# A change to a kernel

A Trainium2 kernel in Tile. Each change is traced through the code before it is run; then its result is given, and at the end why.

## The inputs

From the reference program:

~~~python
D_MODEL = 2048
BATCH = 1
SEQ = 256
DEPTH = 1
N_HEADS = 16
HEAD_DIM = D_MODEL // N_HEADS
N_KV_GROUPS = 4
GROUP_SIZE = N_HEADS // N_KV_GROUPS
Q_DIM = N_HEADS * HEAD_DIM
KV_DIM = N_KV_GROUPS * HEAD_DIM
CMP_LEN = 32
CMP_STRIDE = 16
SEL_BLOCK = 64
SEL_TOPN = 16
WINDOW = 512
Q_BLOCK = 64
SSM_CH = D_MODEL
SSM_GROUP = 16
SSM_NGROUPS = SSM_CH // SSM_GROUP
SSM_STATE = 64
DT_MIN = 1e-3
DT_MAX = 1e-1
D_FF = 4 * D_MODEL
EPS = 1e-6
NEG = -1e30
BIG = 1e6
PROJ_WIDTHS = [Q_DIM, KV_DIM, KV_DIM, KV_DIM, KV_DIM, KV_DIM, KV_DIM,
               3 * N_HEADS, SSM_CH, 2 * D_MODEL]
PROJ_COLS = sum(PROJ_WIDTHS)
PROJ_SPLITS = [int(v) for v in np.cumsum(PROJ_WIDTHS)[:-1]]
kernel_name = "hybrid_nsa_s5_gated_block"
~~~

The reference program's inputs, by name, type and shape:

~~~text
x: float32 [1, 256, 2048]
c: float32 [1, 2048]
w_ada: float32 [1, 2048, 12288]
b_ada: float32 [1, 12288]
g_mix: float32 [1, 2048]
w_in: float32 [1, 2048, 11312]
w_ck1: float32 [1, 32, 128, 128]
w_ck2: float32 [1, 128, 128]
pe_ck: float32 [1, 32, 128]
w_cv1: float32 [1, 32, 128, 128]
w_cv2: float32 [1, 128, 128]
pe_cv: float32 [1, 32, 128]
a_re: float32 [1, 128, 64]
a_im: float32 [1, 128, 64]
log_dt: float32 [1, 128]
b_re: float32 [1, 128, 64, 16]
b_im: float32 [1, 128, 64, 16]
c_re: float32 [1, 128, 16, 64]
c_im: float32 [1, 128, 16, 64]
d_skip: float32 [1, 2048]
w_glu: float32 [1, 2048, 2048]
b_glu: float32 [1, 2048]
w_out: float32 [1, 2048, 2048]
g_mlp: float32 [1, 2048]
w_up: float32 [1, 2048, 8192]
w_down: float32 [1, 8192, 2048]
g_final: float32 [2048]
~~~

## The kernel

This version passes the check below. Parts that the changes do not touch are left out, as marked.

~~~python
from contextlib import ExitStack
import numpy as np
import concourse.bass as bass
import concourse.tile as tile
from concourse import mybir
from concourse._compat import with_exitstack
FT = mybir.dt.float32
FR = mybir.dt.float32r
I32 = mybir.dt.int32
AF = mybir.ActivationFunctionType
OP = mybir.AluOpType
AX = mybir.AxisListType
D = 2048
SEQ = 256
NH = 16
HD = 128
EPS = 1e-6
MAGIC = 12582912.0
C_Q, C_KC, C_KS, C_VS, C_KW, C_VW, C_GT, C_SSM, C_GA, C_GB = (
    0, 2048, 3072, 3584, 4096, 4608, 5120, 5168, 7216, 9264)
# ... lines 21 to 27 stand in the diff
AS0, AS1 = 2, 13
FIN_GAP = 2
LD0, LD1, P10, P11, P1N, IDLE = 8, 12, 12, 8, 69, 3
J_P1, J_P1C = 1, 0
# ... lines 32 to 37 stand in the diff
STK = 0
XL, XO = 1, 0
YL = 3
NORM = 1
TB0, TB1 = 4, 20
CY = (1, 2, 1)
LD2, PB, P1A = 52, 40, 38
CL0, CL1 = -30, -5
W_GB, W_GLU, W_OUT = (2, 16), (6, 10), (8, 0)
SQD = 2
YS = 6
VA, VB, VC = 2, 8, 10
KX = 20
IDLE2 = 2
KY = 0
CHUNKS = [(0, 2), (2, 4), (4, 8), (8, 12), (12, 16)]
LEAD, TAIL = 1, 3
PASS = (2, 3, 0, 1)
def constants():
    m = np.zeros((128, 464), np.float32)
    m[:, 0:128] = np.eye(128, dtype=np.float32)
    causal = np.where(np.arange(128)[None, :] <= np.arange(128)[:, None], 0.0, -1e30)
    end = np.arange(16) * 16 + 31
    ok0 = (end[None, :] <= np.arange(128)[:, None]) & (np.arange(16) < 15)[None, :]
    ok1 = (end[None, :] <= 128 + np.arange(128)[:, None]) & (np.arange(16) < 15)[None, :]
    m[:, 128:144] = np.where(ok0, 0.0, -1e30)
    m[:, 144:272] = causal
    m[:, 272:400] = causal
    m[:, 400:416] = np.where(ok1, 0.0, -1e30)
    m[:, 416:432] = ok0
    m[:, 432:448] = ok1
    m[0::32, 448] = 1.0
    m[:, 449] = 1.0
    return m
@with_exitstack
def block_kernel(ctx, tc, cst_in, x, c, w_ada, b_ada, g_mix, w_in, w_ck2, pe_ck,
                 w_cv2, pe_cv, a_re, a_im, log_dt, b_re, b_im, c_re, c_im, d_skip,
                 w_glu, b_glu, w_out, g_mlp, w_up, w_down, g_final,
                 l_ada1, l_ada2, l_ck1, l_cv1, l_gate, l_keys, l_vals, out):
    nc = tc.nc
    V, A, PE = nc.vector, nc.scalar, nc.tensor
    cp = ctx.enter_context(tc.tile_pool(name="const", bufs=1))
    rp = ctx.enter_context(tc.tile_pool(name="regions", bufs=1))
    wp = ctx.enter_context(tc.tile_pool(name="weights", bufs=1))
    sp = ctx.enter_context(tc.tile_pool(name="staging", bufs=1))
    pp_ = ctx.enter_context(tc.tile_pool(name="psum", bufs=1, space=bass.MemoryType.PSUM))
    dp = ctx.enter_context(tc.tile_pool(name="scratch", bufs=1, space=bass.MemoryType.DRAM))
    def bank(tag):
        return pp_.tile([128, 512], FT, tag=tag, name=tag)
    def pair_bank():
        return pp_.tile([128, 2, 512], FT, tag="T12", name="T12")
    def stage():
        return sp.tile([128, 512], FT, tag="st", name="st", bufs=ST)
    def big4():
        return sp.tile([128, 1024], FT, tag="s4", name="s4", bufs=2)
    def region(tag, n):
        return rp.tile([128, n], FT, tag=tag, name=tag)
    def scratch(name, shape):
        return dp.tile(shape, FT, tag=name, name=name)
    def fr(ap):
        return ap.bitcast(FR)
    def copy(out, in_, scale=1.0):
        A.activation(out=out, in_=in_, func=AF.Copy, scale=scale)
    def tt(out, a, b, op):
        V.tensor_tensor(out=out, in0=a, in1=b, op=op)
    def ts(out, a, s1, op1, s2=None, op2=None):
        if s2 is None:
            V.tensor_scalar(out=out, in0=a, scalar1=s1, scalar2=None, op0=op1)
        else:
            V.tensor_scalar(out=out, in0=a, scalar1=s1, scalar2=s2, op0=op1, op1=op2)
    def stt(out, a, s, b, op0, op1):
        V.scalar_tensor_tensor(out=out, in0=a, scalar=s, in1=b, op0=op0, op1=op1)
    def split(src, hi, lo):
        copy(hi, src)
        tt(lo, src, hi.bitcast(FT), OP.subtract)
    cst = cp.tile([128, 464], FT, name="cst")
    ident = cst[:, 0:128]
    m0 = cst[:, 128:400]
    m1c = cst[:, 400:416]
# ... lines 117 to 124 left out
    gmlp_c, bglu_c, dskip_c, gfin_c = (cols2[:, 16 * i:16 * i + 16] for i in range(4))
# ... lines 126 to 129 left out
    gt1_c, sh2_c, sc2_c, gt2_c = (ada2[:, 16 * i:16 * i + 16] for i in range(4))
    s2 = cp.tile([128, 16], FT, name="s2")
    hb = cp.tile([128, 16], FT, name="hb")
    rbc = cp.tile([128, 256], FT, name="rbc")
# ... lines 134 to 156 left out
    units = []
# ... lines 158 to 160 left out
    def defer(n, fn):
        later.setdefault(now[0] + n, []).append(fn)
# ... lines 163 to 168 left out
    class Unit:
# ... lines 170 to 176 left out
        def prep(self):
            if self.gemm:
                w = self.width
                self.hi = hi_tile()[:, :w]
                copy(self.hi, self.raw[:, :w])
# ... lines 182 to 188 left out
    def run_units(bgs):
        n = len(units)
# ... lines 191 to 197 left out
        gemms = np.cumsum([u.gemm for u in units])
# ... lines 199 to 201 left out
        for i, u in enumerate(units):
            now[0] = u.index = i
            while loaded < min(n, i + (RAW - 2 if at_least(i) else RAW)):
                units[loaded].load()
                loaded += 1
            u.prep()
# ... lines 208 to 241 left out
    def gemm_pass(src, col0, kts, ncol, k_first, k_last, xs, banks, finish, xprep=None, halves=None,
# ... lines 243 to 254 left out
        def run(u, kt0):
# ... lines 256 to 261 left out
            for j in range(ncol // 128):
                o = made["b"][j // 2][:, (j % 2) * 256:(j % 2) * 256 + 256]
                for w, k0 in held:
                    for t in range(per):
                        kt = k0 + t
                        xh, xl = w.xs if w.xprep else (xs[0][:, kt, :], xs[1][:, kt, :])
                        at = slice(t * ncol + j * 128, t * ncol + j * 128 + 128)
                        first, last = kt == kts[0], kt == kts[-1]
# ... lines 270 to 272 left out
                        PE.matmul(out=o, lhsT=w.lo[:, at], rhs=xh, start=False, stop=last, skip_group_check=True)
# ... lines 274 to 282 left out
    def wide_pass(src, col0, pairs, finish):
        made, res = {}, []
        def run(u, k0):
            if k0 == 0:
                made["b"] = [bank(t) for t in BA]
            for j in range(4):
                o = made["b"][j]
                for t in range(2):
                    xp = pairs(k0 + t)
                    at = slice(512 * t + 128 * j, 512 * t + 128 * j + 128)
# ... lines 293 to 311 left out
    def ada1_units(ci):
# ... lines 313 to 315 left out
        for vi, off in enumerate((A_SC1, A_SH1)):
            hold = {}
            for c0 in range(0, w, 256):
                for t0 in range(0, 16, 4):
                    def run(u, t0=t0, c0=c0, vi=vi, hold=hold):
# ... lines 321 to 323 left out
                        if t0 == 12 and c0 + 256 == w:
                            st = stage()
                            copy(st[:, :w], hold["ps"][:, :w])
                            defer(1, lambda: ada1_cols(ci, vi, st))
                    res.append(Unit(four_k(off + k0 * 128 + c0, t0), run, gemm=False))
        return res
    def ada1_cols(ci, vi, st):
        k0, k1 = chunks[ci]
        n = k1 - k0
        ps = bank("T0" if vi == 0 else "T3")
        for j in range(n):
            PE.matmul(out=ps[:, j:j + 1], lhsT=st[:, j * 128:j * 128 + 128], rhs=sel, start=True, stop=True)
        if vi == 0:
            tt(s1[:, k0:k1], ps[:, :n], bada_c[:, 16 + k0:16 + k1], OP.add)
            stt(s1[:, k0:k1], s1[:, k0:k1], 1.0, gmix_c[:, k0:k1], OP.add, OP.mult)
        else:
            tt(sh1[:, k0:k1], ps[:, :n], bada_c[:, k0:k1], OP.add)
            for k in range(k0, k1, 2):
                defer(NORM * (k - k0) // 2, lambda k=k: norm_to(xT, s1, sh1, uh, ul, (k, k + 1)))
    def norm_to(src, s, sh, hi, lo, kts, row=rbc):
        t = {}
        for kt in kts:
# ... lines 346 to 348 left out
            stt(t[kt], src[:, kt, :], s[:, kt:kt + 1], row, OP.mult, OP.mult)
            A.activation(out=hi[:, kt, :], in_=t[kt], func=AF.Identity, bias=sh[:, kt:kt + 1], scale=1.0)
        for kt in kts:
            stt(lo[:, kt, :], t[kt], sh[:, kt:kt + 1], hi[:, kt, :].bitcast(FT), OP.add, OP.subtract)
# ... lines 353 to 395 left out
        ps = bank("A0")
# ... lines 397 to 400 left out
    def x_chain(xs, r2):
# ... lines 402 to 415 left out
        rms_row(bank("A0"))
        ps = bank("A1")
# ... lines 418 to 424 left out
    def rstd(o, ssum, t, rooted=False):
# ... lines 426 to 428 left out
        stt(t, o, -0.5, o, OP.mult, OP.mult)
        tt(t, t, ssum, OP.mult)
        stt(o, t, 1.5, o, OP.add, OP.mult)
    def v_exp(o, src, s):
# ... lines 433 to 436 left out
        stt(r, k, -0.693359375, r, OP.mult, OP.add)
        yield
        stt(r, k, 2.12194440e-4, r, OP.mult, OP.add)
# ... lines 440 to 476 left out
    def s5_prep():
# ... lines 478 to 490 left out
        stt(r, n, -1.5703125, ait, OP.mult, OP.add)
        stt(r, n, -4.837512969970703125e-4, r, OP.mult, OP.add)
        yield
        stt(r, n, -7.54978995489188216e-8, r, OP.mult, OP.add)
# ... lines 495 to 509 left out
        stt(co, r2, -0.5, co, OP.mult, OP.add)
# ... lines 511 to 515 left out
        stt(n, q, -4.0, n, OP.mult, OP.add)
# ... lines 517 to 566 left out
        stt(q2i, lr, 2.0, li, OP.mult, OP.mult)
# ... lines 568 to 582 left out
        ps = half()
# ... lines 584 to 680 left out
    def s5_lambda():
        dm = un["dm"]
        em = tmp.rearrange("p (r q n) -> p r q n", r=2, q=64)
        for qh in range(2):
            qs = slice(32 * qh, 32 * qh + 32)
# ... lines 686 to 771 left out
    def s5_outputs():
# ... lines 773 to 780 left out
        for ct in range(16):
# ... lines 782 to 787 left out
            for j in range(4):
                b = slice(32 * j, 32 * j + 32)
                PE.matmul(out=ps[b, 0:128], lhsT=k0[b, ct * 32:ct * 32 + 32], rhs=u[b, ct, 0, :],
                          start=True, stop=False, tile_position=(32 * j, 32 * j), skip_group_check=True)
            for r_ in range(2):
                for j in range(4):
                    b = slice(32 * j, 32 * j + 32)
                    PE.matmul(out=ps[b, 1:128], lhsT=cm[1][:, r_, 4 * ct + j, :], rhs=xt[:, r_, j, 0:127],
                              start=False, stop=r_ == 1, tile_position=(0, 32 * j), skip_group_check=True)
            for r_ in range(2):
                for j in range(4):
                    b = slice(32 * j, 32 * j + 32)
# ... lines 800 to 803 left out
            stt(st, uf, dskip_c[:, ct:ct + 1], ps[:, 0:256], OP.mult, OP.add)
# ... lines 805 to 810 left out
    def vs_units():
        made = {}
        def run(u, kt):
# ... lines 814 to 816 left out
            for t in range(2):
                xh, xl = uh[:, kt, t * 128:t * 128 + 128], ul[:, kt, t * 128:t * 128 + 128]
                for s in range(2):
                    o = made["b"][2 * t + s]
                    at = slice(512 * s, 512 * s + 512)
# ... lines 822 to 829 left out
    def gate_unit():
        def run(u):
# ... lines 832 to 846 left out
            defer(1, fin)
# ... lines 848 to 855 left out
    def proj_units(col0, dst, kt0, func, scale, wide):
# ... lines 857 to 859 left out
        for g in range(4):
            def finish(b, ps, g=g):
# ... lines 862 to 867 left out
                if b % 2:
# ... lines 869 to 872 left out
                    defer(1, rest)
            res += wide_pass(w_in[0], col0 + 512 * g, pairs, finish)
        return res
    def ada2_units(vec, half, tag):
        off = (A_GT1, A_SH2, A_SC2, A_GT2)[vec] + 1024 * half
        hold = {}
        def run(u, kt):
            if kt == 0:
                hold["a"] = big4()
                ts(hold["a"], u.raw, cond[:, 0:1], OP.mult)
            else:
                stt(hold["a"], u.raw, cond[:, kt:kt + 1], hold["a"], OP.mult, OP.add)
            if kt == 15:
                defer(FIN_GAP, fin1)
        def fin1():
            ps = bank(tag)
            for i in range(2):
                PE.matmul(out=ps[32 * i:32 * i + 32, :], lhsT=ones32, rhs=hold["a"][:, 512 * i:512 * i + 512],
                          start=True, stop=True, tile_position=(0, 32 * i))
            hold["s"] = stage()
            copy(hold["s"][0:64], ps[0:64, :])
            defer(FIN_GAP, fin2)
        def fin2():
            ps = bank(tag)
            for j in range(4):
                PE.transpose(ps[:, 64 * j:64 * j + 64], hold["s"][0:64, 128 * j:128 * j + 128], ident[0:64, 0:64])
            k0 = 16 * vec + 8 * half
            bk = 32 + 16 * vec + 8 * half
            tt(ada2[:, k0:k0 + 8].rearrange("p (h j) -> p h j", h=2),
               ps[:, 0:256].rearrange("p (j h n) -> p h j n", j=4, h=2)[:, :, :, 0],
               bada_c[:, bk:bk + 8].rearrange("p (h j) -> p h j", h=2), OP.add)
            if vec == 2 and half == 1:
                stt(s2, sc2_c, 1.0, gmlp_c, OP.add, OP.mult)
        return [Unit([(lambda r: r, w_ada[0, kt * 128:(kt + 1) * 128, off:off + 1024])],
                     lambda u, k=kt: run(u, k), gemm=False) for kt in range(16)]
    rows = {}
    def row_units():
        def place():
            r = region("RB1", 4096)
            rows["g"], rows["f"] = r[:, 0:2048], r[:, 2048:4096]
            nc.gpsimd.dma_start(out=rows["g"], in_=b_ada[:, A_GT2:A_GT2 + D].to_broadcast([128, D]))
            nc.gpsimd.dma_start(out=rows["f"], in_=g_final.rearrange("(o n) -> o n", o=1).to_broadcast([128, D]))
        def half_units(half):
            off = A_GT2 + 1024 * half
            hold = {}
            def run(u, kt):
                if kt == 0:
                    if half == 0:
                        place()
                    hold["a"] = big4()
                    ts(hold["a"], u.raw, cond[:, 0:1], OP.mult)
                else:
                    stt(hold["a"], u.raw, cond[:, kt:kt + 1], hold["a"], OP.mult, OP.add)
                if kt == 15:
                    defer(FIN_GAP, lambda: fin_(0))
            def fin_(i):
                ps = bank("T3")
                PE.matmul(out=ps, lhsT=ones, rhs=hold["a"][:, 512 * i:512 * i + 512], start=True, stop=True)
                o = rows["g"][:, 1024 * half + 512 * i:1024 * half + 512 * i + 512]
                tt(o, ps, o, OP.add)
                if i == 0:
                    defer(FIN_GAP, lambda: fin_(1))
            return [Unit([(lambda r: r, w_ada[0, kt * 128:(kt + 1) * 128, off:off + 1024])],
                         lambda u, k=kt: run(u, k), gemm=False) for kt in range(16)]
        return half_units(0) + half_units(1)
    def ada2_pe_units(vec, quarter):
        hold = {}
        def run(u, j, half):
            hold[half] = u.raw
            if half == 0:
                return
            if j == 0:
                hold["s"] = big4()[:, 0:512]
            ps = bank("T3")
            for kt in range(16):
                r = hold[kt // 8].rearrange("p (k n) -> p k n", k=8)
                q = 32 * (kt % 4)
                PE.matmul(out=ps[q:q + 32, 0:128], lhsT=cond[:, kt:kt + 1].to_broadcast([128, 32]),
                          rhs=r[:, kt % 8, :], start=kt < 4, stop=kt >= 12, tile_position=(0, q))
            copy(hold["s"][:, 128 * j:128 * j + 128], ps[:, 0:128])
            if j == 3:
                defer(1, fin)
        def fin():
            ps = bank("T3")
            for j in range(4):
                PE.transpose(ps[:, 128 * j:128 * j + 128], hold["s"][:, 128 * j:128 * j + 128], ident)
            k0 = 16 * vec + 4 * quarter
# ... lines 960 to 967 stand in the diff
    at = {}
    def attn_setup():
        r = region("RX", 16384)
        at["r"] = r
        at["q"] = r[:, 0:4096].rearrange("p (h t) -> p h t", h=16)
        at["v"] = r[:, 4096:6144].rearrange("p (t s n) -> p t s n", t=2, s=2)
        at["K"] = r[:, 6144:8256].rearrange("p (g n) -> p g n", g=4)
        at["m"] = r[:, 8256:12352].rearrange("p (h t) -> p h t", h=16)
        at["free"] = r[:, 12352:16384]
        for i, n in enumerate(("tA", "tB")):
            at[n] = region(f"RB{i}", 4096).rearrange("p (h t) -> p h t", h=16)
        nc.sync.dma_start(out=at["K"][:, :, 0:16], in_=d_kc.rearrange("p (g n) -> p g n", g=4))
        vc = cp.tile([128, 512], FT, tag="k0", name="vc")
        nc.sync.dma_start(out=vc[0:32], in_=d_vc)
        at["vc"] = vc.rearrange("p (g n) -> p g n", g=4)
        for g in range(4):
            hs_ = slice(4 * g, 4 * g + 4)
            nc.sync.dma_start(out=at["q"][:, hs_, :], in_=d_q[:, hs_, :])
            for s in range(2):
                nc.sync.dma_start(
                    out=at["K"][:, g, 16:528].rearrange("p (t s n) -> p t s n", t=2, s=2)[:, :, s, :],
                    in_=d_k[:, 4 * s + g, :].rearrange("p (t n) -> p t n", t=2))
            yield
            nc.sync.dma_start(out=at["v"][:, :, :, 128 * g:128 * g + 128], in_=d_v[:, :, :, 128 * g:128 * g + 128])
            nc.sync.dma_start(out=at["tA"][:, hs_, :], in_=d_g[:, hs_, :])
            yield
            yield
    def load_tb():
        for g in range(4):
            hs_ = slice(4 * g, 4 * g + 4)
            nc.sync.dma_start(out=at["tB"][:, hs_, :], in_=d_g[:, 16 + 4 * g:20 + 4 * g, :])
            yield
    cz = {}
    czr = part[3]
    def compress_setup():
        cz["w2"] = czr[:, 0:256]
        pe = czr[0:64, 256:384]
        nc.gpsimd.dma_start(out=pe[0:32], in_=pe_ck[0])
        nc.gpsimd.dma_start(out=pe[32:64], in_=pe_cv[0])
        nc.gpsimd.dma_start(out=cz["w2"][:, 0:128], in_=w_ck2[0])
        nc.gpsimd.dma_start(out=cz["w2"][:, 128:256], in_=w_cv2[0])
        yield
        ps = bank("T0")
        PE.transpose(ps[:, 0:64], pe, ident[0:64, 0:64])
        pet = czr[:, 384:448]
        V.tensor_copy(out=pet, in_=ps[:, 0:64])
        yield
        mv = rx[:, 0:3840].rearrange("p (s v o g n) -> p s v o g n", s=2, v=2, o=16, g=4)
        tk = part[2].rearrange("p (k t) -> p k t", k=8)
        for s in range(2):
            for v in range(2):
                pb = pet[:, 32 * s + 16 * v:32 * s + 16 * v + 16]
                for g in range(4):
                    tt(mv[:, s, v, :, g, :].rearrange("p o n -> p n o"),
                       tk[:, 4 * s + g, 16 * v:16 * v + 240].rearrange("p (n l) -> p n l", l=16),
                       pb.unsqueeze(1).to_broadcast([128, 15, 16]), OP.add)
                    if g % 2:
                        yield
        cz["t"] = mv
    def compress_units():
        hold = {}
        res = []
        for l0 in range(0, 32, 8):
            for s, w in enumerate((l_ck1, l_cv1)):
                def run(u, l0=l0, s=s):
                    hold[s] = u
                    if s == 0:
                        return
                    if l0 == 0:
                        hold["ps"] = bank("T0")
                    ps = hold["ps"]
                    for l in range(l0, l0 + 8):
                        for i in range(2):
                            wl = hold[i].raw.rearrange("p (l e) -> p l e", l=8)[:, l - l0, :]
                            v, o = l // 16, l % 16
                            xs_ = cz["t"][:, i, v, o].rearrange("p g n -> p (g n)")
                            PE.matmul(out=ps[64 * i:64 * i + 60, 0:128], lhsT=xs_, rhs=wl, start=l == 0, stop=l == 31,
                                      tile_position=(0, 64 * i), skip_group_check=True)
                    if l0 == 24:
                        fin1()
                res.append(Unit([(lambda r: r, w[l0 // 8])], run, gemm=False))
        def fin1():
# ... lines 1050 to 1056 left out
            defer(1, lambda: fin2(hid, hv))
        def fin2(hid, hv):
# ... lines 1059 to 1064 left out
            defer(1, lambda: fin3(ht, hv, kc))
# ... lines 1066 to 1078 left out
    def attention():
# ... lines 1080 to 1149 left out
        def values(h):
# ... lines 1151 to 1153 left out
            hd = slice(128 * g, 128 * g + 128)
# ... lines 1155 to 1159 left out
            stt(m[:, h, :], at["tA"][:, h, :], 1.0, ps[:, 0:256], OP.add, OP.mult)
        for h in range(NH + 1):
            if h < NH:
                scores(h)
            if h:
                turn1(h - 1)
                turn2(h - 1)
            if h < NH:
                exps(h)
            yield
            if h < NH:
                weigh(h)
            if h:
                values(h - 1)
            yield
    def glu_units():
        res = []
        ry = {}
        def xs_of(kt0):
            if "h" not in ry:
                ry["h"], ry["l"] = uh, ul
                ry["n"] = 0
            while ry["n"] < min(16, kt0 + 2):
                k = ry["n"]
                split(un["ys"][:, k, :], ry["h"][:, k, :], ry["l"][:, k, :])
                ry["n"] += 1
        un["split"] = xs_of
        class View:
            def __init__(self, key):
                self.key = key
            def __getitem__(self, i):
                xs_of(i[1] + YL)
                return ry[self.key][i]
        for g in range(4):
            def finish(b, ps, g=g):
                st = stage()
                ct = g * 4 + 2 * b
                for j in range(2):
                    A.activation(out=st[:, 256 * j:256 * j + 256], in_=ps[:, 256 * j:256 * j + 256], func=AF.Tanh,
                                 scale=0.5, bias=hb[:, ct + j:ct + j + 1])
                ys = un["ys"][:, ct:ct + 2, :].rearrange("p k t -> p (k t)")
                tb = at["tB"][:, ct:ct + 2, :].rearrange("p k t -> p (k t)")
                stt(st, st, 1.0, ys, OP.add, OP.mult)
                stt(tb, tb, 1.0, st, OP.add, OP.mult)
            us = gemm_pass(w_glu[0], 512 * g, list(range(16)), 512, True, True, (View("h"), View("l")), BA[:2], finish,
                           joint=J_GLU)
            res += us
        return res
    hs = {}
    def out_units():
        def slot(i):
            if "s" not in hs:
                hs["s"] = region("RB0", 4096)
            f = hs["s"]
            return fr(f[:, 512 * i:512 * i + 256]), fr(f[:, 512 * i + 256:512 * i + 512])
        res = []
        for g in range(2):
            made = {}
            def xprep(kt, g=g, made=made):
                for k in range(kt, min(16, kt + 1 + XO)):
                    if k not in made:
                        made[k] = hi, lo = slot(k % 8)
                        m2 = at["m"][:, k, :]
                        if g == 0:
                            stt(m2, at["tB"][:, k, :], 0.5, m2, OP.mult, OP.add)
                        copy(hi, m2, scale=0.5)
                        stt(lo, m2, 0.5, hi.bitcast(FT), OP.mult, OP.subtract)
                return made[kt]
            def finish(b, ps, g=g):
                if "h" not in hs:
                    hs["r"] = region("RS", 4096)
                    hs["h"] = hs["r"].rearrange("p (k t) -> p k t", k=16)
                acc = at["free"][:, 0:512]
                ct = g * 8 + 2 * b
                for j in range(2):
                    stt(hs["h"][:, ct + j, :], ps[:, 256 * j:256 * j + 256], gt1_c[:, ct + j:ct + j + 1],
                        at["q"][:, ct + j, :], OP.mult, OP.add)
                hv = hs["h"][:, ct:ct + 2, :].rearrange("p k t -> p (k t)")
                if g == 0:
                    defer(1, lambda: sumsq(hv, acc, ct == 0))
# ... lines 1240 to 1247 stand in the diff
            nc.gpsimd.dma_start(out=at["q"], in_=d_xT)
            old()
            defer(4, sqrt_table)
        res[0].prep = first
        return res
    def sqrt_table():
        A.activation(out=small[:, 6:7], in_=one, func=AF.Sqrt)
    sums = {}
    def sumsq(h, acc, first):
        if first:
            A.activation(out=acc, in_=h, func=AF.Square)
        else:
            st = stage()
            A.activation(out=st, in_=h, func=AF.Square)
            defer(1, lambda: tt(acc, acc, st, OP.add))
    def squares(b, h, acc, sq, turn=None):
        A.activation(out=sq, in_=h, func=AF.Square)
        if b == 0:
            sums["ps"], sums["sq"] = pair_bank(), []
        ps = sums["ps"][:, 0]
        def add(t, first=False, last=False):
            for j in range(2):
                for k in range(2):
                    PE.matmul(out=ps[:, k:k + 1], lhsT=t[:, 256 * j + 128 * k:256 * j + 128 * k + 128], rhs=one,
                              start=first and j == 0 and k == 0, stop=last and j == 1, skip_group_check=True)
        if b and b <= SQD:
            tt(acc, acc, sums["sq"][b - 1], OP.add)
        if turn:
            turn()
        if b == 3:
            add(acc, first=True)
            for t in sums["sq"][SQD:]:
                add(t)
            add(sq, last=True)
            sv = small[:, 0:2]
            ts(sv, ps[:, 0:2], 1.0 / D, OP.mult, EPS, OP.add)
            rstd(small[:, 2:4], sv, small[:, 4:6])
        sums["sq"].append(sq)
    def rms_row(ps):
        for t in range(2):
            PE.matmul(out=ps[:, t * 128:t * 128 + 128], lhsT=small[:, 2 + t:3 + t].to_broadcast([128, 128]),
                      rhs=ident, start=t == 0, stop=True, skip_group_check=True)
        copy(rbc, ps[:, 0:256])
        return ps[:, 0:256]
    u2 = {}
    def u2_start(row):
        u2["r"] = r = region("RU", 8192)
        u2["h"] = fr(r[:, 0:4096]).rearrange("p (k t) -> p k t", k=16)
        u2["l"] = fr(r[:, 4096:8192]).rearrange("p (k t) -> p k t", k=16)
        for kt in range(0, 16, 2):
            if kt < 2:
                u2_tile(kt, row)
            else:
                defer(kt - U2_AHEAD, lambda kt=kt: u2_tile(kt, rbc))
    def u2_tile(kt, row):
        norm_to(hs["h"], s2, sh2_c, u2["h"], u2["l"], (kt, kt + 1), row)
    h1 = {}
    def up_units():
        res = []
        def pairs(kt):
            return fr(u2["r"]).rearrange("p (s k t) -> p k s t", s=2, k=16)[:, kt]
        class Part:
            def __init__(self, key):
                self.key = key
            def __getitem__(self, i):
                return u2[self.key][i]
        def first(b, ps):
            if "h" not in h1:
                h1["h"] = region("RX", 16384).rearrange("p (k t) -> p k t", k=64)
            o = h1["h"][:, 2 * b:2 * b + 2, :].rearrange("p k t -> p (k t)")
            A.activation(out=o, in_=ps, func=AF.Relu)
            defer(1, lambda: A.activation(out=o, in_=o, func=AF.Square))
        res += gemm_pass(w_up[0], 0, list(range(16)), 1024, True, True, (Part("h"), Part("l")), BA, first, joint=J_UP)
        for g in range(2, 16):
            def finish(b, ps, g=g):
                if b % 2 == 0:
                    h1["st"] = stage()
                st = h1["st"][:, 256 * (b % 2):256 * (b % 2) + 256]
                copy(st, ps[:, 256:512])
                tt(st, ps[:, 0:256], st, OP.add)
                if b % 2:
                    st = h1["st"]
                    ct = g * 4 + b - 1
                    o = h1["h"][:, ct:ct + 2, :].rearrange("p k t -> p (k t)")
                    defer(1, lambda: stt(o, st, 0.0, st, OP.max, OP.mult))
            res += wide_pass(w_up[0], 512 * g, pairs, finish)
        return res
    fin = {}
    def h_tokens():
        fin["u"] = region("RU", 8192)
        fin["h"] = fin["u"][:, 0:4096].rearrange("p (t n) -> p t n", t=2)
        fin["m"] = fin["u"][:, 4096:6144]
        for i in range(8):
            t, q = i // 4, i % 4
            ps = bank(("T0", "T3")[i % 2])
            for j in range(4):
                PE.transpose(ps[:, 128 * j:128 * j + 128], hs["h"][:, 4 * q + j, 128 * t:128 * t + 128], ident)
            copy(fin["h"][:, t, 512 * q:512 * q + 512], ps)
            yield
    def down_units():
        def slot(i):
            if "r" not in fin:
                fin["r"] = region("RB0", 4096)
            f = fin["r"]
            return fr(f[:, 512 * i:512 * i + 256]), fr(f[:, 512 * i + 256:512 * i + 512])
        res = []
        for g in range(2):
            made, held, acc = {}, [], {}
            def xprep(kt, made=made):
                for k in range(kt, min(64, kt + 1 + XL)):
                    if k not in made:
                        made[k] = slot(k % 8)
                        split(h1["h"][:, k, :], *made[k])
                return made[kt]
            def finish(t, c, ps):
                h = fin["h"][:, t, 512 * c:512 * c + 512]
                cs = slice(512 * c, 512 * c + 512)
                m = fin["m"][:, 512 * (2 * t + c % 2):512 * (2 * t + c % 2) + 512]
                if c < 2:
                    if t == 0:
                        tt(m, ps, rows["g"][:, cs], OP.mult)
                    else:
                        copy(m, ps)
                    def rest():
                        if t == 1:
                            tt(m, m, rows["g"][:, cs], OP.mult)
                        tt(h, m, h, OP.add)
                    def square():
                        A.activation(out=m, in_=h, func=AF.Square, accum_out=ssq[:, 4 * t + c:4 * t + c + 1])
                    defer(4 + 2 * (2 * t + c), rest)
                    defer(6 + 2 * (2 * t + c), square)
                    defer(14 + 2 * (2 * t + c), lambda: tt(h, h, rows["f"][:, cs], OP.mult))
                    return
# ... lines 1381 to 1400 stand in the diff
                ts(s_, s_, 1.0 / D, OP.mult, EPS, OP.add)
                A.activation(out=small[:, 4 + t:5 + t], in_=s_, func=AF.Sqrt)
            def roots(t):
                rstd(*(small[:, 2 * i + t:2 * i + t + 1] for i in (1, 0, 2)), rooted=True)
            def store(t, q):
                r_ = small[:, 2 + t:3 + t]
                v = fin["h"][:, t, 512 * q:512 * q + 512]
                if q >= 2:
                    stt(v, v, r_, rows["f"][:, 512 * q:512 * q + 512], OP.mult, OP.mult)
                else:
                    A.activation(out=v, in_=v, func=AF.Copy, scale=r_)
                nc.sync.dma_start(out=out[0, t * 128:t * 128 + 128, 512 * q:512 * q + 512], in_=v)
            def run(u, kt, g=g, held=held, acc=acc, finish=finish):
                if kt == 0:
                    acc["b"] = [bank(t) for t in BA]
                held.append((u, kt))
                if kt != 63 and 64 - kt <= J_DOWN[g]:
                    return
                for t in range(2):
                    for s_ in range(2):
                        o = acc["b"][2 * t + s_]
                        at_ = slice(512 * s_, 512 * s_ + 512)
                        for w, k in held:
                            xh, xl = (x_[:, 128 * t:128 * t + 128] for x_ in w.xs)
                            PE.matmul(out=o, lhsT=xh, rhs=w.hi[:, at_], start=k == 0, stop=False)
                            PE.matmul(out=o, lhsT=xl, rhs=w.hi[:, at_], start=False, stop=False)
                            PE.matmul(out=o, lhsT=xh, rhs=w.lo[:, at_], start=False, stop=k == 63)
                        if kt == 63:
                            finish(t, 2 * g + s_, o)
                held.clear()
            for kt in range(64):
                u_ = Unit([(lambda r: r, w_down[0, kt * 128:(kt + 1) * 128, 1024 * g:1024 * g + 1024])],
                          lambda u, k=kt, run=run: run(u, k), xprep=lambda k=kt, xprep=xprep: xprep(k))
                u_.joint = J_DOWN[g] > 1 and kt == 63
                res.append(u_)
        return res
    def weave(main, extra, tail=6, head=0):
        if not extra:
            return list(main)
        res, ie = [], 0
        for i, u in enumerate(main):
            res.append(u)
            want = max(0, min(len(extra), (i + 1 - head) * len(extra) // (len(main) - tail - head)))
            res += extra[ie:want]
            ie = want
        return res
    with tc.manual_schedule():
        units += ada1_units(0)
        for ci in range(1, len(chunks)):
            units += merge(ada1_units(ci), first_pass_units(ci - 1))
        units += first_pass_units(len(chunks) - 1)
        e2 = []
        for h in range(6):
            if h in ADA_PE:
                e2 += ada2_pe_units(h // 2, 2 * (h % 2)) + ada2_pe_units(h // 2, 2 * (h % 2) + 1)
            else:
                e2 += ada2_units(h // 2, h % 2, "T12")
        marks["vs"] = len(units)
        vs = vs_units()
        units += vs[:VA] + weave(vs[VA:VB], compress_units(), 0) + vs[VB:VC]
        marks["E"] = len(units)
        dist = iter(np.cumsum([0] + ADA2))
        def some(a=[next(dist)]):
            lo_, a[0] = a[0], next(dist)
            return e2[lo_:a[0]]
        units += weave(vs[VC:] + gate_unit(), some())
        marks["ga"] = len(units)
        units += weave(proj_units(C_GA, d_g, 0, AF.Tanh, 0.5, True), some())
        marks["q"] = len(units)
        units += weave(proj_units(C_Q, d_q, 0, AF.Copy, HD ** -0.5, True), some())
        marks["gb"] = len(units)
        units += weave(proj_units(C_GB, d_g, 16, AF.Tanh, 0.5, False), some(), *W_GB)
        marks["glu"] = len(units)
        units += weave(glu_units(), some(), *W_GLU)
        marks["out"] = len(units)
        units += weave(out_units(), some(), *W_OUT)
# ... lines 1477 to 1483 stand in the diff
        def at_(name, f, nxt):
            return int(marks[name] + f * (marks[nxt] - marks[name]))
        bgs = [
            dict(name="x", gen=x_chain(xs, r2), start=0, end=6, total=6, tick=True),
            dict(name="xw", gen=keep_x(), start=marks["vs"] - KX, end=marks["vs"] - KX, total=1),
            dict(name="ld", gen=s5_loads(), start=LD0, end=LD0, total=1, tick=True),
            dict(name="ld2", gen=s5_loads2(), start=LD1, end=LD2, total=4, tick=True),
            dict(name="p1", gen=s5_prep(), start=P10, end=PB, total=P1A, tick=True),
            dict(name="p2", gen=s5_operands(), start=PB + 1, end=marks["vs"] - P11, total=P1N + 4 * sum(CY) + IDLE + IDLE2, tick=True),
            dict(name="cmp", gen=compress_setup(), start=marks["vs"] - 2, end=marks["vs"] + 3, total=12),
            dict(name="lam", gen=s5_lambda(), start=marks["vs"] + EM0, end=marks["vs"] + EM1, total=12, tick=True),
            dict(name="keep", gen=s5_keep(), start=marks["vs"] + EM1 + 1, end=marks["E"] - 2, total=4, tick=True),
            dict(name="chan", gen=s5_channels(), start=marks["vs"] + U0, end=marks["vs"] + U1, total=4, tick=True),
            dict(name="stk", gen=s5_inputs(), start=marks["vs"] + KI, end=marks["vs"] + KI, total=1),
            dict(name="in", gen=(x_ for _ in range(1) for x_ in un["E"]), start=marks["E"] + 1, end=marks["ga"] - 1, total=16),
            dict(name="scan", gen=s5_scan(), start=marks["ga"], end=at_("gb", SCAN_END, "glu"), total=128),
            dict(name="mat0", gen=s5_matrices(0), start=marks["q"] + CL0, end=marks["q"] + CL1, total=4, tick=True),
            dict(name="mat1", gen=s5_matrices(1), start=marks["gb"] + CM0, end=marks["gb"] + CM1, total=4, tick=True),
            dict(name="outs", gen=s5_outputs(), start=at_("gb", SCAN_END, "glu") + 1, end=marks["glu"] - 1, total=17),
            dict(name="load", gen=attn_setup(), start=marks["glu"] + AS0, end=marks["glu"] + AS1, total=13),
            dict(name="tb", gen=load_tb(), start=marks["glu"] + TB0, end=marks["glu"] + TB1, total=4, tick=True),
            dict(name="ht", gen=h_tokens(), start=marks["down"] + 6, end=marks["down"] + 46, total=8),
            dict(name="attn", gen=attention(), start=marks["glu"] + ATTN_WAIT, end=marks["out"] - 2, total=34),
        ]
        run_units(bgs)
_INS = ["x", "c", "w_ada", "b_ada", "g_mix", "w_in", "w_ck1", "w_ck2", "pe_ck", "w_cv1", "w_cv2", "pe_cv",
        "a_re", "a_im", "log_dt", "b_re", "b_im", "c_re", "c_im", "d_skip", "w_glu", "b_glu", "w_out",
        "g_mlp", "w_up", "w_down", "g_final"]
def layouts(inputs):
    ada, w_in = np.asarray(inputs["w_ada"])[0], np.asarray(inputs["w_in"])[0]
    def both(c0, c1):
        return np.concatenate([w_in[:, c:c + 512].reshape(16, 128, 512) for c in (c0, c1)], axis=2)
    res = {
        "l_ada1": ada[:, :4096].reshape(4, 4, 128, 16, 256).transpose(3, 0, 2, 1, 4).reshape(16, 4, 128, 1024),
        "l_ada2": ada[:, 4096:10240].reshape(2, 8, 128, 48, 128).transpose(3, 0, 2, 1, 4).reshape(48, 2, 128, 1024),
    }
    for n in ("ck1", "cv1"):
        w = np.asarray(inputs["w_" + n])[0]
        res["l_" + n] = w.reshape(4, 8, 128, 128).transpose(0, 2, 1, 3).reshape(4, 128, 1024)
    res["l_gate"] = w_in[:, C_GT:C_GT + 48].reshape(16, 128, 48).transpose(1, 0, 2).reshape(128, 768)
    res["l_keys"] = both(C_KS, C_KW)
    res["l_vals"] = both(C_VS, C_VW)
    return res
def kernel(**inputs):
    import concourse.bacc as _bacc
    import concourse.tile as _tile
    from concourse import mybir as _mybir
    from concourse.bass_utils import run_bass_kernel_spmd as _run
    nc = _bacc.Bacc("TRN2", target_bir_lowering=False, num_devices=1, dynamic_dma_scratch_size=4096)
    arrays = {"in_cst_dram": constants()}
    for name in _INS:
        if name in ("w_ck1", "w_cv1"):
            continue
        arrays[f"in_{name}_dram"] = np.ascontiguousarray(inputs[name])
    for name, a in layouts(inputs).items():
        arrays[f"in_{name}_dram"] = np.ascontiguousarray(a)
    args = [nc.dram_tensor(n, a.shape, _mybir.dt.from_np(a.dtype), kind="ExternalInput").ap()
            for n, a in arrays.items()]
    o = nc.dram_tensor("out_0_dram", (1, SEQ, D), FT, kind="ExternalOutput").ap()
    with _tile.TileContext(nc) as tc:
        block_kernel(tc, *args, o)
    r = _run(nc, [arrays], core_ids=[0])
    return r.results[0]["out_0_dram"]
~~~

## The check

Each version is built for the chip and then run in the instruction-level simulator with its race detector on. The run must end, and the outputs must be finite and agree with the reference within bounds. A version can fail by a data race, a semaphore race, a deadlock, NaN or inf, wrong values, a read of memory that it has not written, or a refusal by the build. The simulator fills memory that was never written with NaN and refuses most reads of bytes that still belong to an earlier tile. Tile gives a tile its slot at its first write; tiles of one tag take their slots in the order in which the code first writes them, while other ready work may be reordered; a deadlock over slots is found when the kernel is built.

## Change 1, to the kernel above

~~~diff
--- before.py
+++ after.py
@@ -21,7 +21,7 @@
 A_SH1, A_SC1, A_GT1, A_SH2, A_SC2, A_GT2 = (i * D for i in range(6))
 RAW, HI, LO = 7, 3, 3
 SPLIT = 2
-ADA2 = [0, 16, 16, 16, 32, 16]
+ADA2 = [0, 16, 16, 16, 32, 0, 16]
 ADA_PE = (0, 1, 3, 4, 5)
 SCAN_END = 0.4
 ATTN_WAIT = 5
@@ -32,6 +32,7 @@
 J_PROJ, J_GLU, J_OUT, J_UP, J_DOWN = 1, 1, (1, 2), 1, (1, 3)
 UP_WAIT = 6
 U2_AHEAD = 2
+RMS_GAP = 3
 ST = 3
 CM0, CM1 = 3, 12
 EM0, EM1, U0, U1, KI = 1, 7, 9, 11, 12
@@ -960,8 +961,9 @@
             V.tensor_reduce(out=ada2[:, k0:k0 + 4], in_=ps.rearrange("p (j g n) -> p j g n", j=4, g=4)[:, :, :, 0],
                             axis=AX.X, op=OP.add)
             tt(ada2[:, k0:k0 + 4], ada2[:, k0:k0 + 4], bada_c[:, 32 + k0:36 + k0], OP.add)
-            if vec == 2 and quarter == 3:
-                stt(s2, sc2_c, 1.0, gmlp_c, OP.add, OP.mult)
+            if vec == 2:
+                q4 = slice(4 * quarter, 4 * quarter + 4)
+                stt(s2[:, q4], sc2_c[:, q4], 1.0, gmlp_c[:, q4], OP.add, OP.mult)
         return [Unit([(lambda r: r, l_ada2[4 * (4 * vec + quarter) + j, half])],
                      lambda u, j=j, half=half: run(u, j, half), gemm=False)
                 for j in range(4) for half in range(2)]
@@ -1240,8 +1242,7 @@
                 else:
                     squares(b, hv, acc, at["free"][:, 512 + 512 * b:1024 + 512 * b])
                     if b == 3:
-                        row = rms_row(sums["ps"][:, 1])
-                        u2_start(row)
+                        defer(RMS_GAP, lambda: u2_start(rms_row(sums["ps"][:, 1])))
             res += gemm_pass(w_out[0], 1024 * g, list(range(16)), 1024, True, True, None, BA, finish, xprep=xprep,
                              joint=J_OUT[g])
         def first(old=res[0].prep):
@@ -1381,20 +1382,19 @@
                 tt(m, ps, rows["g"][:, cs], OP.mult)
                 tt(h, m, h, OP.add)
                 A.activation(out=m, in_=h, func=AF.Square, accum_out=ssq[:, 4 * t + c:4 * t + c + 1])
+                if (t, c) == (0, 3):
+                    mean(0)
                 if (t, c) == (1, 2):
-                    mean(0)
+                    roots(0)
+                    store(0, 0)
+                    store(0, 1)
                 if (t, c) == (1, 3):
-                    roots(0)
+                    store(0, 3)
                     mean(1)
-                    store(0, 3)
+                    store(0, 2)
                     roots(1)
-                    store(0, 0)
-                    store(1, 3)
-                    store(0, 1)
-                    store(1, 2)
-                    store(1, 0)
-                    store(0, 2)
-                    store(1, 1)
+                    for q in (0, 3, 1, 2):
+                        store(1, q)
             def mean(t):
                 s_ = small[:, t:t + 1]
                 V.tensor_reduce(out=s_, in_=ssq[:, 4 * t:4 * t + 4], axis=AX.X, op=OP.add)
@@ -1477,7 +1477,9 @@
         marks["up"] = len(units)
         up = up_units()
         up[0].lo_first = up[1].lo_first = True
-        units += up[:UP_WAIT] + weave(up[UP_WAIT:], row_units())
+        last = some()
+        assert len(last) == 16
+        units += up[:2] + last[:8] + weave(up[2:UP_WAIT + 5], last[8:], 1) + weave(up[UP_WAIT + 5:], row_units())
         marks["down"] = len(units)
         units += down_units()
         xs, r2 = prelude()
~~~

### Trace

1. The diff, in its order.
 - `ADA2` gains an entry 0, so the last 16 of `e2` move from the `out` phase to a new `last`.
 - `RMS_GAP = 3` is a new constant.
 - `ada2_pe_units.fin` writes `s2` in column quarters, for every quarter of vec 2, instead of once in full.
 - `out_units.finish` defers `rms_row` on `sums["ps"][:, 1]` (tag T12) and `u2_start` by 3.
 - `down_units.finish` reorders `mean`, `roots` and `store`, which touch `small`, `ssq` and `fin["h"]`.
 - The unit list of `up` becomes `up[:2] + last[:8] + weave(up[2:11], last[8:], 1) + weave(up[11:], row_units())`.

2. Does the assert hold? `np.cumsum([0] + ADA2)` is 0, 0, 16, 32, 48, 80, 80, 96. The default of `some` takes the first 0. The calls give 0:0 (vs), 0:16 (ga), 16:32 (q), 32:48 (gb), 48:80 (glu), 80:80 (out) and 80:96 (last). `e2` holds six groups: five PE groups of 2 x 8 units and one of 16, which makes 96. `len(last)` is 16. The empty list in `out` returns through `if not extra`. No call finds the iterator exhausted.

3. Which units are in `last`? Indices 80:96 are h = 5: `ada2_pe_units(2, 2)` and then `ada2_pe_units(2, 3)`. So `last[:8]` makes quarter 2 (`s2` columns 8 to 11) and `last[8:]` makes quarter 3 (columns 12 to 15). Quarters 0 and 1 come from h = 4, indices 64:80, in the glu phase.

4. Are the quarter writes right in shape? `k0 = 16 * vec + 4 * quarter` is 32, 36, 40, 44 and `sc2_c` is `ada2[:, 32:48]`, so `sc2_c[:, q4]` is exactly what the preceding `tt` wrote. h = 4 and h = 5 are both in `ADA_PE`, so all four quarters have a writer. The operands are SBUF slices of [128, 4] on VectorE, and the scalar is an immediate. The same-engine read-after-write, which the Trainium skill's VectorE page says needs a semaphore, is a tracked dependency between tiles here.

5. Does `defer(0, ...)` get lost when `u2_start` itself runs from a deferred call? For kt = 2, `defer(kt - U2_AHEAD, ...)` is `defer(0)`. The passing code does this too: `ada1_cols` runs by `defer(1, ...)` and for k = k0 calls `defer(NORM * (k - k0) // 2, ...)`, again 0. The norms of its first pair would be missing otherwise, so a zero delay inside a deferred call is served.

6. Can `up[0]` read `u2["h"]` before `u2_start` has made it? Let n0 be `marks["up"]`. Lines 208 to 241, which fix how far a gemm's run lags its prep, are left out. With no lag, `u2_start` at n0 + 2 would follow the run of `up[0]` at n0 and the dict lookup would fail. A lag counted in gemm units (`gemms = np.cumsum(...)`) would hold `up[0]` until `up[2]` is prepared, past the eight fillers. This place stays open on the printed lines.

7. When is each column of `s2` read? `u2_tile(kt)` calls `norm_to(hs["h"], s2, ...)`, whose `stt(t[kt], src[:, kt, :], s[:, kt:kt + 1], row, ...)` reads column kt. Let L be the lag with which the last `out` unit finishes, in steps. `u2_start` runs at n0 - 1 + L + 3 = n0 + 2 + L. Tiles 0 to 3 run at that step, tile 4 at n0 + 4 + L, tile 8 at n0 + 8 + L, tile 12 at n0 + 12 + L and tile 14 at n0 + 14 + L. `defer` counts in `now[0]`, which `now[0] = u.index = i` sets for every unit, fillers included.

8. When is each column written? `up[0]`, `up[1]` are n0, n0 + 1. `last[0..7]` are n0 + 2 to n0 + 9, and `fin` follows by `defer(1, fin)`: columns 8 to 11 at n0 + 10 at the earliest. In the weave, main has 9 units and tail is 1, so `want` is (i + 1) * 8 // 8 = i + 1: `up[2]` at n0 + 10, `last[8]` at n0 + 11, then alternating, with `last[15]` at n0 + 25 and `up[10]` at n0 + 26. Columns 12 to 15 are written at n0 + 26 at the earliest.

9. Could a lag close this gap? Tile 12 at n0 + 12 + L must not precede n0 + 26, so L would have to be 14 or more. With three `hi` tiles (`HI = 3`) and `up[:2]` ahead of the fillers, a gemm lag of two puts the finish near n0 + 1, so L is about 2. Tile 12 then runs near n0 + 14, and tile 14 near n0 + 16. Even a lag that passed the eight fillers, with the finish near n0 + 10, puts tile 12 near n0 + 23, still before n0 + 26.

10. Would the dependency tracker order it? The read of `s2[:, 12:13]` is issued in code before the only write of that column. A tracker sees a write after a read there, and keeps the read first. The old whole-tile write of `s2` is removed, `s2` has its own name in a pool with `bufs=1`, and no printed line writes columns 12 to 15 earlier. The read meets bytes that were never written.

11. The `down` tail: `mean(0)` at (0, 3) follows the `ssq` columns 2 and 3, and columns 0 and 1 come from `square` at deferrals 6 and 8 after the first pass of g = 0, many units earlier. `roots(0)` precedes every `store(0, ...)`, `mean(1)` and `roots(1)` precede `store(1, ...)`, and all eight stores remain: (0: 0, 1, 3, 2) and (1: 0, 3, 1, 2). `roots(0)` writes columns 0, 2 and 4 of `small`, apart from 1, 3 and 5. This closes.

12. T12 in the deferred row: `sums["ps"]` is a pair bank, and the only printed user of "T12" among the later units is h = 2, long past. `ada2_pe_units` uses T3. This closes as well.

13. Weighing. The `KeyError` of step 6 depends on hidden lines and is contradicted by the evident shape of the schedule. The early read of `s2` columns 12 to 15 follows from printed indices for any plausible lag. The forecast is a read of never-written memory.

Verdict before the run: it reads memory that it has not written, or goes out of bounds (chance of passing: 10 in 100).

### Result

The version read memory that it had not written, or went out of bounds.

~~~text
RuntimeError: Attempt to read data for sbuf tensor s2_79 (id: 13) accessed memory that's uninitialized
~~~

## Trying a fix

Steps 8 to 10 hold: `s2_79` is the single tile `s2`, whose columns 12 to 15 are first written after `u2_tile(12)` reads them. Step 8's quarter 2 is nearly as tight. Eight units moved back into `out` supply both writes in time and keep eight fillers after `up[:2]`.

~~~diff
--- before.py
+++ after.py
@@ -22,5 +22,5 @@
 RAW, HI, LO = 7, 3, 3
 SPLIT = 2
-ADA2 = [0, 16, 16, 16, 32, 0, 16]
+ADA2 = [0, 16, 16, 16, 32, 8, 8]
 ADA_PE = (0, 1, 3, 4, 5)
 SCAN_END = 0.4
@@ -1479,6 +1479,6 @@
         up[0].lo_first = up[1].lo_first = True
         last = some()
-        assert len(last) == 16
-        units += up[:2] + last[:8] + weave(up[2:UP_WAIT + 5], last[8:], 1) + weave(up[UP_WAIT + 5:], row_units())
+        assert len(last) == 8
+        units += up[:2] + last + up[2:UP_WAIT + 5] + weave(up[UP_WAIT + 5:], row_units())
         marks["down"] = len(units)
         units += down_units()
~~~

Indices 80:88 now write columns 8 to 11 in the `out` phase. Indices 88:96 fill n0 + 2 to n0 + 9, so columns 12 to 15 come about n0 + 10, before tile 12 at n0 + 12 + L. The sum stays 96. The new risk is that `up[2:11]` loses its fillers and may run close behind the `u2` tiles; with a gemm lag of two each tile still comes first. The reordered `down` tail is untested. Chance of passing: 77 in 100.

The patched version passed the check.

The pass confirms the order in the simulator; the patched version was not run on a chip. The patch cures the fault: `s2` columns 8 to 15 are written before tiles 8 and 12 read them. It gives up half of the move out of `out` and the fillers among `up[2:11]`. The gemm lag of two in the forecast is a guess at left-out lines, and so is L of about 2 behind "nearly as tight": with L = 2 the write of quarter 2 and the read of tile 8 both fall at n0 + 10, while quarter 3 comes 12 steps after the read of tile 12. The message names the tile and no column, and the patch moves both quarters earlier, so the runs do not show whether tile 8 already read too early. The reordered `down` tail passed too, though no run tested it alone.

## Why change 1 failed

Rule: most reads of SBUF need a write that comes earlier in the code order, since a tracker cannot make a read wait for a write that is traced after it. A delay given to `defer` counts units and does not follow the units that produce the data. In the passing kernel the 16 units of h = 5, whose last `fin` wrote all of `s2`, were woven into `out_units()`, before `marks["up"]`.

A chip would be harmed (not run): the code order lets `norm_to` scale `u2` with whatever bytes `s2` held.

The trace in hindsight. The forecast was right, by the right cause. Steps 7 to 10 decide it, and a recount of the weave agrees: `up[9]` at n0 + 24, `last[15]` at n0 + 25, `up[10]` at n0 + 26. Step 11 says that `roots(0)` writes column 0 of `small`; the printed lines of `rstd` only read that column, as `ssum`, and write columns 2 and 4, and it is `mean(0)` that writes column 0. The step's conclusion does not depend on this. Step 9's "L is about 2" rests on left-out lines and is a guess, but its bound of n0 + 23 for a late finish does not need it. Step 6 stayed open; the failing version was built and stopped on `s2`, not on a dictionary lookup, so `u2["h"]` did not fail first. The patched version leaves `up[0]`, `up[1]`, eight fillers and `up[2]` at the same steps from n0, and it passed. The defers of `u2_start` and its tiles, the zero delay of step 5 included, are unchanged in it.

To carry over. When producer units are moved in among the units that use them, count in the scheduler's own steps, fillers included, when each column is written and when each deferred call reads it.
